# A change to a kernel

A Trainium2 kernel in raw Bass for eight cores. Each change is traced through the code before it is run; then its result is given, and at the end why.

## The inputs

From the reference program:

~~~python
D_MODEL = 1024
BATCH = 8
SEQ = 4096
DEPTH = 1
DA_HEADS = 4
DA_V_DIM = D_MODEL // (2 * DA_HEADS)
DA_HEAD_DIM = DA_V_DIM // 2
A_QK = DA_HEADS * 2 * DA_HEAD_DIM
A_V = DA_HEADS * DA_V_DIM
Q_BLOCK = 128
GLA_HEADS = 4
GLA_DV = D_MODEL // (2 * GLA_HEADS)
GLA_DK = GLA_DV // 2
B_QK = GLA_HEADS * GLA_DK
B_V = GLA_HEADS * GLA_DV
GLA_GATE_RANK = 16
GLA_TAU = 16.0
GLA_CHUNK = 64
RMS_EPS = 1e-6
SPLITS = (A_QK, A_QK, A_V, A_V,
          B_QK, B_QK, B_V, B_V, GLA_GATE_RANK,
          D_MODEL, D_MODEL)
D_IN = sum(SPLITS)
kernel_name = 'hybrid_diffattn_gla_gated_merge'
def setup_inputs(seed: int = 0) -> dict:
    key = jax.random.key(seed)
    ks = jax.random.split(key, 16)
    L = DEPTH
    nrm = jax.random.normal
    f32 = jnp.float32
    return {
        'x': nrm(ks[0], (BATCH, SEQ, D_MODEL), f32),
        'g_pre': 1.0 + 0.05 * nrm(ks[1], (L, D_MODEL), f32),
        'w_in': nrm(ks[2], (L, D_MODEL, D_IN), f32) * D_MODEL ** -0.5,
        'lam_q1': 0.1 * nrm(ks[3], (L, DA_HEAD_DIM), f32),
        'lam_k1': 0.1 * nrm(ks[4], (L, DA_HEAD_DIM), f32),
        'lam_q2': 0.1 * nrm(ks[5], (L, DA_HEAD_DIM), f32),
        'lam_k2': 0.1 * nrm(ks[6], (L, DA_HEAD_DIM), f32),
        'g_sub_a': 1.0 + 0.05 * nrm(ks[7], (L, DA_V_DIM), f32),
        'w_alpha': nrm(ks[8], (L, GLA_GATE_RANK, B_QK), f32) * GLA_GATE_RANK ** -0.5,
        'b_alpha': 0.1 * nrm(ks[9], (L, B_QK), f32),
        'g_sub_b': 1.0 + 0.05 * nrm(ks[10], (L, GLA_DV), f32),
        'w_up_a': nrm(ks[11], (L, A_V, D_MODEL), f32) * A_V ** -0.5,
        'w_up_b': nrm(ks[12], (L, B_V, D_MODEL), f32) * B_V ** -0.5,
        'w_out': nrm(ks[13], (L, D_MODEL, D_MODEL), f32) * D_MODEL ** -0.5,
        'g_post': 1.0 + 0.05 * nrm(ks[14], (L, D_MODEL), f32),
    }
~~~

## The kernel

This version passes the check below. Parts that the changes do not touch are left out, as marked.

~~~python
import math
from contextlib import ExitStack
import numpy as np
import ml_dtypes
import concourse.bass as bass
import concourse.mybir as mybir
from concourse.bass_utils import run_bass_kernel_spmd
F32 = mybir.dt.float32
BF16 = mybir.dt.bfloat16
I32 = mybir.dt.int32
AF = mybir.ActivationFunctionType
ALU = mybir.AluOpType
AX = mybir.AxisListType
S = 4096
D = 1024
T = 512
NT = S // T
DIN = 5648
EPS = 1e-6
LAM_INIT = 0.8 - 0.6 * math.exp(-0.3 * 0)
SLOPES = [2.0 ** (-8.0 * (h + 1) / 4) for h in range(4)]
C_QA, C_KA, C_VA, C_ZA, C_QB, C_VB, C_ZB, C_LR, C_GA, C_GB = 0, 512, 1024, 1536, 2048, 2560, 3072, 3584, 3600, 4624
W_QA, W_KA, W_VA, W_ZA, W_QK, W_VB, W_ZB, W_G, W_U, W_O = 0, 1, 2, 3, 4, 5, 6, 7, 11, 13
PLAIN_COL = {W_QA: C_QA, W_KA: C_KA, W_VA: C_VA, W_ZA: C_ZA, W_QK: C_QB, W_VB: C_VB, W_ZB: C_ZB}
NCHUNK = 15
EXP_SHIFT = 20.0
NORM_Q, NORM_K = 2.5, 160.0
UNDERFLOW = 104.0
REACH = [min(S, math.ceil((2.0 * math.sqrt(NORM_Q * NORM_K) + UNDERFLOW) / s / 128.0 + 127.0 / 128.0) - 1) for s in SLOPES]
ENGS = ("pe", "act", "dve", "pool", "sp")
SEM_LAT = 0.15
class _Buf:
    __slots__ = ("pool", "seq", "i", "users", "left", "before")
    def __init__(self, pool, seq):
        self.pool = pool
        self.seq = seq
        self.i = None
        self.users = []
        self.left = 0
        self.before = ()
# ... lines 41 to 43 left out
class _Prog:
    def __init__(self):
        self.ops = []
        self.last_writer = {}
        self.readers = {}
        self.stream = None
        self.work = {}
        self.early = {}
        self.pools, self.fifo, self.made, self.given, self.base, self.limit = {}, {}, {}, {}, {}, {}
    def pool(self, name, n, fifo=True, early=0):
        self.pools[name] = [None] * (n + early)
        self.base[name] = n
        self.limit[name] = None
        self.fifo[name] = fifo
        self.made[name] = 0
        self.given[name] = 0
    def close(self, name):
        self.limit[name] = self.made[name]
    def at(self, *stream):
        self.stream = stream
    def buf(self, pool):
        self.made[pool] += 1
        return _Buf(pool, self.made[pool] - 1)
    def op(self, alts, fn, reads=(), writes=(), dma=None, nbytes=0, mode=None, atom=None, claim=(), after=(), table=None):
        o = _Op()
        o.alts, o.fn, o.eng = alts, fn, None
        o.is_dma, o.nbytes = dma is not None, nbytes
        o.sem, o.val, o.needs_inc = dma, 0, o.is_dma
        o.idx, o.mode, o.atom, o.table = len(self.ops), mode, atom, table
        o.stream = self.stream
        o.prio = self.work.get(o.stream, 0.0)
        if "pe" in alts:
            self.work[o.stream] = o.prio + alts["pe"][0]
        o.succ, o.start, o.fin, o.ready = [], 0.0, 0.0, 0.0
        deps = {}
        for k in reads:
            w = self.last_writer.get(k)
            if w is not None:
                deps[w.idx] = (w, 0)
        for k in writes:
            for r in self.readers.get(k, ()):
                deps.setdefault(r.idx, (r, 1))
            w = self.last_writer.get(k)
            if w is not None and deps.get(w.idx, (w, 9))[1] != 0:
                deps[w.idx] = (w, 2)
        deps.pop(o.idx, None)
        o.deps = list(deps.values())
        pre = {}
        for k in after:
            for r in self.readers.get(k, ()):
                pre[r.idx] = r
            w = self.last_writer.get(k)
            if w is not None:
                pre[w.idx] = w
        o.pre = [r for i, r in pre.items() if i not in deps]
        o.bufs = []
        if self.early:
            for k in list(reads) + list(writes):
                b = k[0] if isinstance(k, tuple) else k
                if isinstance(b, _Buf) and b.pool in self.early:
                    self.readers.setdefault(self.early[b.pool], []).append(o)
        for k in list(reads) + list(writes) + list(claim):
            b = k[0] if isinstance(k, tuple) else k
            if isinstance(b, _Buf) and b not in o.bufs:
                o.bufs.append(b)
                b.users.append(o)
                b.left += 1
        for k in reads:
            self.readers.setdefault(k, []).append(o)
        for k in writes:
            self.last_writer[k] = o
            self.readers[k] = []
        self.ops.append(o)
        return o
# ... lines 118 to 142 left out
        def place(pool, n):
            late = self.limit[pool] is not None and self.given[pool] >= self.limit[pool]
            free_at = []
            for i, b in enumerate(pools[pool][:self.base[pool]] if late else pools[pool]):
                if b is None:
                    free_at.append((0.0, i))
                elif b.left == 0:
                    free_at.append((max(u.fin for u in b.users) + SEM_LAT, i))
            if len(free_at) <= n:
                return None, 0.0
            t, i = sorted(free_at)[n]
            return i, t
# ... lines 155 to 245 left out
    def report(self, avail):
        for nm, bs in self.pools.items():
            print(nm, [(b.seq, b.left, b.users[0].idx) if b else None for b in bs], "given", self.given[nm])
        for e in ENGS:
            for x in avail[e][:5]:
                print(e, x.idx, [(b.pool, b.seq, b.i) for b in x.bufs])
    def emit(self, block_engines, sem_of):
        ops = self.ops
        def waits(o, d, kind):
            if d.is_dma or d.eng != o.eng:
                return True
            return o.eng in ("act", "dve", "pool")
        for o in ops:
            for d, kind in o.deps:
                if not d.is_dma and waits(o, d, kind):
                    d.needs_inc = True
        cnt = dict.fromkeys(ENGS, 0)
# ... lines 263 to 274 left out
        for n, o in enumerate(ops):
            kn = known[o.eng]
            need = []
            for d in sorted((d for d, kind in o.deps if waits(o, d, kind)), key=lambda d: -at_issue[d.idx][0]):
                if kn.get(id(d.sem), 0) >= d.val:
                    continue
# ... lines 281 to 289 left out
            def body(e):
                for o in my_ops:
                    need = {}
                    for sem, v in waits_of[o.idx]:
                        need[id(sem)] = (sem, max(v, need.get(id(sem), (None, 0))[1]))
                    for sem, v in need.values():
                        e.wait_ge(sem, v)
                    ins = o.fn(e)
                    if o.needs_inc and ins is not None:
                        ins.then_inc(o.sem, 16 if o.is_dma else 1)
            return body
        for eng_name, deco in block_engines.items():
            deco(make(eng_name))
def _pe(n):
    return {"pe": (max(n / 2400.0 + 0.0025, 0.025), 0.17)}
def _dve(n, rate=1.0, scalars=0):
    return (0.068 + 0.06 * scalars + n / rate / 960.0, 0.095)
def _act(n, psum=False):
    return ((0.051 if psum else 0.093) + n / 1200.0, 0.115)
def _pool(n):
    return (0.25 + n / 350.0, 0.05)
def _build(ntiles=NT):
    nc = bass.Bass("TRN2", target_bir_lowering=False, dynamic_dma_scratch_size=1024)
    def din(name, shape, dt=F32):
        return nc.dram_tensor(name, shape, dt, kind="ExternalInput").ap()
    x = din("x", [S, D])
    w_in = din("w_in", [D, DIN])
    w_up = [din("w_up_a", [512, D]), din("w_up_b", [512, D])]
    w_out = din("w_out", [D, D])
    w_alpha = din("w_alpha", [16, 256])
    smalls_d = din("smalls", [128, 12])
    lamv_d = din("lamv", [128, 256])
    gpost_d = din("gpost", [128, D])
    ident_d = din("ident", [128, 128], BF16)
    tri_d = din("tri4", [128, 512], BF16)
    ef_d = din("eftab", [128, 8])
    rmask_d = din("resetmask", [128, 512], BF16)
    out = nc.dram_tensor("out", [S, D], F32, kind="ExternalOutput").ap()
    wsc = nc.dram_tensor("wsc", [NCHUNK, 128, 4096], BF16).ap()
    with ExitStack() as es:
        def SB(name, shape, dt):
            return es.enter_context(nc.sbuf_tensor("sb_" + name, shape, dt))
        def PSM(name, shape, dt):
            return es.enter_context(nc.psum_tensor("ps_" + name, shape, dt))
        KT = SB("KT", [128, 4, S], BF16)
        V = SB("V", [128, 4 * NT, 4, 130], BF16)
        NW = 3
        NWX = 1
        vx = V[:, 2 * NT:4 * NT, :, :].rearrange("p g h c -> p (g h c)")
        wbuf = [SB(f"wbuf{i}", [128, 4096], BF16) for i in range(NW)] + [None]
        wlr = SB("wlr", [128, 8, 128], BF16)
        walpha = SB("walpha", [128, 256], BF16)
        xr = [SB(f"xr{i}", [128, 1024], F32) for i in range(2)]
        xa = [SB(f"xa{i}", [128, 1024], F32) for i in range(2)] + xr
        hT = [SB(f"hT{i}", [128, 8, T], BF16) for i in range(2)]
        QT = [SB(f"QT{i}", [128, 4, T], BF16) for i in range(2)]
        szA = SB("szA", [128, 4, T], BF16)
# ... lines 347 to 352 left out
        wbuf[NW] = yT.rearrange("p a b -> p (a b)")
        hT.append(vx[:, 0:4096].rearrange("p (a b) -> p a b", a=8))
        gaT = [gaT, vx[:, 4096:6144].rearrange("p (a b) -> p a b", a=4)]
        gbT += [vx[:, 6144:8192].rearrange("p (a b) -> p a b", a=4)]
        NTMP = 5
        tmp = [SB(f"tmp{i}", [128, T], F32) for i in range(NTMP)]
        gl = SB("gl", [128, 2, T], F32)
        cum = SB("cum", [128, 2, T], F32)
        qtT = SB("qtT", [128, 2, 2, T], BF16)
# ... lines 362 to 364 left out
        gatedB = [SB(f"gatedB{i}", [128, T], BF16) for i in range(2)]
        lrT = SB("lrT", [128, T], BF16)
        state = SB("state", [128, 2, 128], F32)
        ste = SB("ste", [128, 2, 128], F32)
        stbf = SB("stbf", [128, 2, 128], BF16)
        eblast = SB("eblast", [128, 2, 4], F32)
        ATs = SB("ATs", [128, T], BF16)
        NPT = 4
        PT = [SB(f"PT{i}", [128, 2, T], BF16) for i in range(NPT)]
        NO = 4
        oaf = [SB(f"oaf{i}", [128, 128], F32) for i in range(NO)]
        otmp = [SB(f"otmp{i}", [128, 128], F32) for i in range(2)]
        ident = SB("ident", [128, 128], BF16)
        tri4 = SB("tri4", [128, T], BF16)
        eft = SB("eft", [128, 8], F32)
        rmask = SB("rmask", [128, T], BF16)
        gpost = SB("gpost", [128, D], F32)
        smalls = SB("smalls", [128, 12], F32)
        scq = SB("scq", [128, 8], F32)
        scu = SB("scu", [128, 2], F32)
        lams = SB("lams", [128, 8], F32)
        mhalf = SB("mhalf", [128, 4], F32)
        nbal = SB("nbal", [128, 2], F32)
        NST = 4
        statA, statF, statB, statE = ([SB(f"stat{c}{i}", [128, 12], F32) for i in range(NST)] for c in "AFBE")
        ones = SB("ones", [128, 128], BF16)
        blk = SB("blk", [128, 2], BF16)
        nrm = SB("nrm", [128, 2, 16], F32)
        nok = SB("nok", [128, 32], F32)
        ncnt = SB("ncnt", [128, 2], F32)
        ncb = SB("ncb", [128, 2], BF16)
        flag = SB("flag", [128, 2], I32)
        lamv = tmp[0][:, 0:256]
        lamt = tmp[0][:, 256:384]
        wlr_st = tmp[1][:, 0:128].rearrange("p (kc c) -> p kc c", kc=8)
        walpha_st = tmp[1][0:16, 128:384]
        NSTG = 8
        stg = [KT[:, i // 2, 2048 + (i % 2) * 1024:2048 + (i % 2 + 1) * 1024].bitcast(F32) for i in range(NSTG)]
        qk = PSM("qk", [128, 4, 512], F32)
        acc = [PSM(f"acc{i}", [128, 512], F32) for i in range(2)]
        NPG = 2
        pg = [PSM(f"pg{i}", [128, 512], F32) for i in range(NPG)]
        sems = {}
        def sem_of(name):
            if name not in sems:
                sems[name] = es.enter_context(nc.semaphore("s_" + name))
            return sems[name]
# ... lines 412 to 414 left out
        def program(sparse):
            P = _Prog()
            for nm, n in (("pg", NPG), ("w", NW), ("xa", 2), ("xr", 2), ("hb", 2), ("tmp", NTMP), ("PT", NPT), ("oaf", NO), ("otmp", 2),
                          ("statA", NST), ("statF", NST), ("statB", NST), ("statE", NST), ("stg", NSTG - 4), ("gatedB", 2)):
                P.pool(nm, n, nm not in ("pg", "tmp"), {"w": NWX, "xa": 2, "hb": 4, "stg": 4}.get(nm, 0))
            def hx(t):
                return 2 if t == 0 else t % 2
            def yx(t):
                return 1 if t == 1 else 0
            def yv(t, j):
                return KT[:, 2 + j // 4, 2048 + (j % 4) * T:2048 + (j % 4 + 1) * T] if t == 1 else yT[:, j, :]
            def gx(t):
                return 1 if t == 0 else 0
            def ptr(b):
                return pg[b.i][:, :].bitcast(BF16).rearrange("p (n c) -> p n c", c=128)
            def load(fn_out, src, sem, writes, nbytes, reads=()):
                return P.op({"sp": (0.38, 0.0)}, lambda e: e.dma_start(out=fn_out(), in_=src), reads=reads, writes=writes, dma=sem,
                            nbytes=nbytes)
            def copy(out_f, in_f, reads, writes, n, psum=True, bf_in=False, engs=("dve", "act")):
                alts = {}
                if "dve" in engs:
                    alts["dve"] = _dve(n, (2.0 if bf_in else 1.0) if psum else 2.0)
                if "act" in engs:
                    alts["act"] = _act(n, psum)
                if "pool" in engs:
                    alts["pool"] = _pool(n)
                def fn(e):
                    if e is nc.scalar:
                        return e.activation(out=out_f(), in_=in_f(), func=AF.Copy)
                    return e.tensor_copy(out=out_f(), in_=in_f())
                return P.op(alts, fn, reads=reads, writes=writes)
            def mm(out_f, lhsT, rhs, start, stop, n, reads, writes, mode="full", atom=None, claim=(), after=(), **kw):
                lf = lhsT if callable(lhsT) else (lambda: lhsT)
                rf = rhs if callable(rhs) else (lambda: rhs)
                return P.op(_pe(n), lambda e: e.matmul(out=out_f(), lhsT=lf(), rhs=rf(), start=start, stop=stop, **kw),
                            reads=reads, writes=writes, mode=mode, atom=atom, claim=claim, after=after)
            def transpose(out_f, in_f, reads, writes, after=()):
                return P.op(_pe(128), lambda e: e.transpose(out=out_f(), in_=in_f(), identity=ident[:]), reads=list(reads) + ["ident"],
                            writes=writes, mode="full", after=after)
            def dma_transpose(out_f, in_f, reads, writes, nbytes):
                return P.op({"sp": (0.38, 0.0)}, lambda e: e.dma_start_transpose(out=out_f(), in_=in_f()), reads=reads, writes=writes,
                            dma=lambda: "tr_" + writes[0], nbytes=2 * nbytes)
            consts = ((ident[:], ident_d, "ident", 0), (smalls[:], smalls_d, "smalls", 0),
                      (eft[:], ef_d, "eft", 1), (lamv, lamv_d, "lamv", 1), (walpha_st, w_alpha, "wast", 1), (tri4[:], tri_d, "tri4", 1),
                      (rmask[:], rmask_d, "rmask", 1),
                      (wlr_st, w_in[:, C_LR:C_LR + 16].rearrange("(kc p) c -> p kc c", p=128), "wlrst", 1), (gpost[:], gpost_d, "gpost", 2))
            for n in range(3):
                P.at((-3, -0.95, -0.3)[n], 0)
                keys = []
                for dst, src, key, m in consts:
                    if m == n:
                        load(lambda dst=dst: dst, src, lambda n=n: f"cst{n}", [key], 60000)
                        keys.append(key)
                for k in keys:
                    P.last_writer[k] = P.ops[-1]
            P.at(-0.95, 0)
            setup = {"lamv": P.buf("tmp"), "w": P.buf("tmp")}
            b_lam, b_w = setup["lamv"], setup["w"]
            b_lam.i, b_w.i = 0, 1
            P.pools["tmp"][0], P.pools["tmp"][1] = b_lam, b_w
            def small(eng, n, fn, reads, writes):
                return P.op({eng: _pool(n) if eng == "pool" else (_act(n) if eng == "act" else _dve(n))}, fn, reads=reads, writes=writes)
            small("pool", 4, lambda e: e.memset(mhalf[:], -0.5), [], ["mhalf"])
            small("pool", 256, lambda e: e.memset(state[:], 0.0), [], ["state"])
            small("pool", 128, lambda e: e.memset(stbf[:], 0.0), [], ["stbf"])
            if sparse:
                small("pool", 128, lambda e: e.memset(ones[:], 1.0), [], ["ones"])
                small("pool", 32, lambda e: e.memset(nrm[:], 0.0), [], ["nrm0", "nrm1"])
                for m in range(2):
                    for mm_ in range(2):
                        small("dve", 1, lambda e, m=m, mm_=mm_: e.memset(blk[64 * m:64 * m + 64, mm_:mm_ + 1], float(m == mm_)), [], [f"blk{m}{mm_}"])
            small("pool", 1024, lambda e: e.memset(qtT[:], 0.0), [], ["qtT0", "qtT1"])
            def v_ef(half):
                for par in range(2):
                    vv = V[:, half * 2 * NT:(half + 1) * 2 * NT, :, 128].rearrange("p (g two) h -> p g two h", two=2)[:, :, par, :]
                    small("dve", 64, lambda e, vv=vv, par=par: e.tensor_copy(out=vv, in_=eft[:, par * 4:par * 4 + 4].unsqueeze(1).to_broadcast([128, NT, 4])),
                          ["eft"], [f"Vef{half}{par}"] + ([f"hT2_{s}" for s in range(4)] + [f"gaT1{s}" for s in range(4)] + [f"gbT2{s}" for s in range(4)] if half else []))
            v_ef(0)
            small("dve", 64, lambda e: e.tensor_tensor(out=lamt[:, 0:64], in0=lamv[:, 0:64], in1=lamv[:, 64:128], op=ALU.mult),
                  ["lamv", b_lam], ["lamt0"])
            small("dve", 64, lambda e: e.tensor_tensor(out=lamt[:, 64:128], in0=lamv[:, 128:192], in1=lamv[:, 192:256], op=ALU.mult),
                  ["lamv", b_lam], ["lamt1"])
            small("dve", 128, lambda e: e.reduce_sum(out=lams[:, 0:2], in_=lamt.rearrange("p (a b) -> p a b", a=2), axis=AX.X),
                  ["lamt0", "lamt1", b_lam], ["lams01"])
            small("act", 2, lambda e: e.activation(out=lams[:, 2:4], in_=lams[:, 0:2], func=AF.Exp), ["lams01"], ["lams23"])
            small("dve", 1, lambda e: e.tensor_tensor(out=lams[:, 4:5], in0=lams[:, 3:4], in1=lams[:, 2:3], op=ALU.subtract), ["lams23"], ["nlam0"])
            small("dve", 1, lambda e: e.tensor_scalar(out=lams[:, 5:6], in0=lams[:, 4:5], scalar1=-LAM_INIT, scalar2=None, op0=ALU.add),
                  ["nlam0"], ["nlam"])
            small("dve", 2, lambda e: e.tensor_scalar(out=nbal[:], in0=smalls[:, 10:12], scalar1=-1.0, scalar2=None, op0=ALU.mult),
                  ["smalls"], ["nbal"])
            small("dve", 8, lambda e: e.tensor_scalar(out=scq[:], in0=smalls[:, 0:8], scalar1=0.125, scalar2=None, op0=ALU.mult), ["smalls"], ["scq"])
            small("dve", 1, lambda e: e.tensor_scalar(out=scu[:, 0:1], in0=smalls[:, 8:9], scalar1=(1.0 - LAM_INIT) * 0.5, scalar2=None, op0=ALU.mult),
                  ["smalls"], ["scu0"])
            small("dve", 1, lambda e: e.tensor_scalar(out=scu[:, 1:2], in0=smalls[:, 9:10], scalar1=0.5, scalar2=None, op0=ALU.mult), ["smalls"], ["scu1"])
            small("pool", 512, lambda e: e.memset(wlr[:], 0.0), [], ["wlr"])
            small("pool", 256, lambda e: e.memset(walpha[:], 0.0), [], ["walpha"])
            small("dve", 256, lambda e: e.tensor_copy(out=walpha[0:16, :], in_=walpha_st), ["wast", b_w], ["walpha"])
            small("dve", 128, lambda e: e.tensor_tensor(out=wlr[:, :, 0:16], in0=wlr_st, in1=smalls[:, 0:8].unsqueeze(2).to_broadcast([128, 8, 16]), op=ALU.mult),
                  ["wlrst", "smalls", b_w], ["wlr"])
            def fill(t):
                P.at(t, t + 1, "fill")
            converted = set()
            WB = [-0.2] * 3 + [0.5] * 4 + [2.2] * 8
            def piece(w, k, c, src, rearr, scale, skey):
                b = P.buf("stg")
                P.op({"sp": (0.38, 0.0)}, lambda e: e.dma_start(out=stg[b.i] if rearr is None else stg[b.i].rearrange("p (a c) -> p a c", a=rearr), in_=src),
                     writes=[b], dma=lambda: f"stg{b.i}", nbytes=262144, claim=[w])
                def fn(e):
                    dst = wbuf[w.i][:, k * 512:(k + 1) * 512]
                    if e is nc.scalar:
                        return e.activation(out=dst, in_=stg[b.i], func=AF.Copy, scale=scale)
                    return e.tensor_scalar(out=dst, in0=stg[b.i], scalar1=scale, scalar2=None, op0=ALU.mult)
                P.op({"dve": _dve(512, 2.0, 1), "act": (0.6, 0.115), "pool": (1.2, 0.05)}, fn, reads=[b, "stgdone"] + skey, writes=[(w, k)])
            def acquire(c):
                if c not in converted:
                    return convert(c)
                w = P.buf("w")
                P.op({"sp": (0.38, 0.0)}, lambda e: e.dma_start(out=wbuf[w.i][:, :], in_=wsc[c]), reads=[f"wsc{c}"],
                     writes=[(w, k) for k in range(8)], dma=lambda: f"wld{w.i}", nbytes=1 << 20)
                return w
            def convert(c, stretch=None):
# ... lines 536 to 557 left out
                return w
            def group(b, n, reads, lhs, rhs, count=512, claim=(), after=(), out_f=None, last=(), mode="full"):
                for kc in range(n):
                    mm(out_f or (lambda: pg[b.i][:, :]), lambda kc=kc: lhs(kc), lambda kc=kc: rhs(kc), kc == 0, kc == n - 1, count,
                       reads if kc in (0, n - 1) else [], [b] + (list(last) if kc == n - 1 else []), mode=mode, claim=claim if kc == 0 else (),
                       after=after if kc == 0 else ())
            def wk(w):
                return [(w, k) for k in range(8)]
            def fm(w, t, col, b, claim=(), after=(), last=()):
                group(b, 8, wk(w) + [f"hT{hx(t)}_{s}" for s in range(4)], lambda kc: wbuf[w.i][:, kc * 512 + col:kc * 512 + col + 128],
                      lambda kc: hT[hx(t)][:, kc, :], claim=claim, after=after, last=last)
            def tm(w, t, s, b, claim=(), after=()):
                group(b, 8, wk(w) + [f"hT{hx(t)}_{s}"], lambda kc: hT[hx(t)][:, kc, s * 128:(s + 1) * 128],
                      lambda kc: wbuf[w.i][:, kc * 512:(kc + 1) * 512], claim=claim, after=after)
            def stage_a(t):
                P.at(t - 0.6, t - 0.15, "a") if t > 1 else P.at((-2, -0.5)[t], (-1, -0.3)[t], "a")
                for s in range(4):
# ... lines 575 to 588 left out
                    if t > 1:
                        dma_transpose(lambda t=t, s=s: hT[hx(t)][:, :, s * 128:(s + 1) * 128], lambda h=h: hb[h.i][:, :], [h], [f"hT{hx(t)}_{s}"], 262144)
                        continue
                    b = P.buf("pg")
                    for kc in range(8):
                        transpose(lambda kc=kc, b=b: ptr(b)[:, kc, :], lambda kc=kc, h=h: hb[h.i][:, kc * 128:(kc + 1) * 128], [h], [b],
                                  after=[f"hT{hx(t)}_{s}"])
                    copy(lambda t=t, s=s: hT[hx(t)][:, :, s * 128:(s + 1) * 128], lambda b=b: ptr(b), [b], [f"hT{hx(t)}_{s}"], 1024, bf_in=True)
            def silu(w, t, s, dst, key):
                b, z = P.buf("pg"), P.buf("tmp")
                tm(w, t, s, b, claim=[z], after=[f"{key}{s}"])
                P.op({"act": _act(512, True)}, lambda e: e.activation(out=tmp[z.i][:], in_=pg[b.i][:], func=AF.Tanh, scale=0.5), table="tanh", reads=[b], writes=[z])
                P.op({"dve": _dve(512)}, lambda e: e.scalar_tensor_tensor(out=dst[:, s, :], in0=tmp[z.i][:], scalar=1.0, in1=pg[b.i][:], op0=ALU.add,
                                                                         op1=ALU.mult), reads=[b, z], writes=[f"{key}{s}"])
            def b_qa(w, t):
                for j in range(4):
                    b = P.buf("pg")
                    fm(w, t, j * 128, b, after=[f"QT{t % 2}_{j}"])
                    copy(lambda j=j: QT[t % 2][:, j, :], lambda b=b: pg[b.i][:], [b], [f"QT{t % 2}_{j}"], 512)
                norms(0, lambda j: QT[t % 2][:, j, :], [f"QT{t % 2}_{j}" for j in range(2)])
            def norms(of, src, keys):
                if not sparse:
                    return
                z, b = P.buf("tmp"), P.buf("pg")
                sq = lambda: tmp[z.i][:].bitcast(BF16).rearrange("p (j c) -> p j c", j=2)
                for j in range(2):
                    P.op({"pool": (1.3, 0.1)}, lambda e, j=j: e.tensor_tensor(out=sq()[:, j, :], in0=src(j), in1=src(j), op=ALU.mult),
                         reads=[keys[j]], writes=[(z, j)])
                for n in range(8):
                    mm(lambda n=n: pg[b.i][:, 2 * n:2 * n + 2], lambda n=n: sq()[:, n // 4, (n % 4) * 128:(n % 4 + 1) * 128], blk[:], True, True, 64,
                       [(z, 0), (z, 1), "blk00", "blk01", "blk10", "blk11"], [b], claim=[z])
                P.op({"dve": _dve(16)}, lambda e: e.tensor_tensor(out=nrm[:, of, :], in0=nrm[:, of, :], in1=pg[b.i][:, 0:16], op=ALU.max),
                     reads=[b, f"nrm{of}"], writes=[f"nrm{of}"])
            def verdict():
                for of, bound in enumerate((NORM_Q, NORM_K)):
                    P.op({"dve": _dve(16)}, lambda e, of=of, bound=bound: e.tensor_scalar(
                        out=nok[:, of * 16:of * 16 + 16], in0=nrm[:, of, :], scalar1=bound, scalar2=None, op0=ALU.is_le),
                        reads=[f"nrm{of}"], writes=[f"nok{of}"])
                P.op({"dve": _dve(32)}, lambda e: e.reduce_sum(out=ncnt[:], in_=nok[:].rearrange("p (a b) -> p a b", a=2), axis=AX.X),
                     reads=["nok0", "nok1"], writes=["ncnt"])
                P.op({"dve": _dve(2)}, lambda e: e.tensor_copy(out=ncb[:], in_=ncnt[:]), reads=["ncnt"], writes=["ncb"])
                b = P.buf("pg")
                mm(lambda: pg[b.i][:, 0:2], ones[:], ncb[:], True, True, 64, ["ones", "ncb"], [b])
                P.op({"dve": _dve(2)}, lambda e: e.tensor_scalar(out=ncnt[:], in0=pg[b.i][:, 0:2], scalar1=2048.0, scalar2=None, op0=ALU.not_equal),
                     reads=[b], writes=["ncnt"])
                P.op({"dve": _dve(1)}, lambda e: e.tensor_tensor(out=flag[:, 0:1], in0=ncnt[:, 0:1], in1=ncnt[:, 1:2], op=ALU.max),
                     reads=["ncnt"], writes=["flag"])
            def b_ka(w, t):
                for j in range(4):
                    b = P.buf("pg")
                    fm(w, t, j * 128, b)
                    copy(lambda j=j: KT[:, j, t * T:(t + 1) * T], lambda b=b: pg[b.i][:], [b], [f"KT{j}_{t}"] + (["stgdone"] + [f"yT1_{i}" for i in range(8)] if t == 4 else []), 512)
                norms(1, lambda j: KT[:, j, t * T:(t + 1) * T], [f"KT{j}_{t}" for j in range(2)])
                if sparse and t == ntiles - 1:
                    verdict()
            def b_va(w, t):
                if t == 4:
                    v_ef(1)
                for s in range(4):
                    b = P.buf("pg")
                    tm(w, t, s, b)
                    g = 4 * t + s
                    P.op({"dve": _dve(512)}, lambda e, g=g, b=b: e.tensor_tensor(
                        out=V[:, g, :, 0:128], in0=pg[b.i][:].rearrange("p (h c) -> p h c", h=4),
                        in1=eft[:, (g % 2) * 4:(g % 2) * 4 + 4].unsqueeze(2).to_broadcast([128, 4, 128]), op=ALU.mult),
                        reads=[b, "eft", f"Vef{g // (2 * NT)}{g % 2}"], writes=[f"V{g}"])
            def stage_batt(t, ws):
                for i, (c, f) in enumerate(((W_QA, b_qa), (W_KA, b_ka), (W_VA, b_va))):
                    if i == len(ws):
                        ws.append(acquire(c))
                    f(ws[i], t)
            def stage_za(t):
                w = acquire(W_ZA)
                for s in range(4):
                    silu(w, t, s, szA, "szA")
            def stage_glaproj(t):
                w = acquire(W_VB)
                for s in range(4):
                    b = P.buf("pg")
                    tm(w, t, s, b, after=[f"vb{s}"])
                    copy(lambda s=s: vb[:, s, :], lambda b=b: pg[b.i][:], [b], [f"vb{s}"], 512)
                P.at(t + 0.3, t + 0.5, "g")
                b = P.buf("pg")
                group(b, 8, ["wlr"] + [f"hT{hx(t)}_{s}" for s in range(4)], lambda kc: wlr[:, kc, :], lambda kc: hT[hx(t)][:, kc, :],
                      after=["lrT"], out_f=lambda b=b: pg[b.i][:, :])
                copy(lambda: lrT[:, :], lambda b=b: pg[b.i][:, :], [b], ["lrT"], 512)
                for c in range(2):
                    b = P.buf("pg")
                    mm(lambda b=b: pg[b.i][:], walpha[:, c * 128:(c + 1) * 128], lrT[:, :], True, True, 512, ["walpha", "lrT"], [b], after=[f"gl{c}"])
                    P.op({"act": (0.57, 0.115)}, lambda e, c=c, b=b: e.activation(out=gl[:, c, :], in_=pg[b.i][:], func=AF.Exp, scale=-1.0,
                                                                                  bias=nbal[:, c:c + 1]), reads=[b, "nbal"], writes=[f"gl{c}"])
                P.op({"act": _act(1024)}, lambda e: e.activation(out=gl[:, :, :], in_=gl[:, :, :], func=AF.Ln, bias=1.0, scale=1.0), table="ln",
                     reads=["gl0", "gl1"], writes=["gl0", "gl1"])
                for c in range(2):
                    P.op({"dve": (1.12, 0.095)}, lambda e, c=c: e.tensor_tensor_scan(out=cum[:, c, :], data0=rmask[:, :], data1=gl[:, c, :], initial=0.0,
                                                                               op0=ALU.mult, op1=ALU.add), reads=[f"gl{c}", "rmask"], writes=[f"cum{c}"])
                P.op({"act": _act(1024)}, lambda e: e.activation(out=gl[:, :, :], in_=cum[:, :, :], func=AF.Exp, scale=-1.0 / 16.0),
                     reads=["cum0", "cum1"], writes=["gl0", "gl1"])
                P.op({"act": _act(1024)}, lambda e: e.activation(out=cum[:, :, :], in_=cum[:, :, :], func=AF.Exp, scale=1.0 / 16.0),
                     reads=["cum0", "cum1"], writes=["cum0", "cum1"])
                P.op({"dve": _dve(8)}, lambda e: e.tensor_copy(out=eblast[:], in_=gl[:, :, :].rearrange("p c (s j) -> p c s j", j=128)[:, :, :, 127]),
                     reads=["gl0", "gl1"], writes=["eblast"])
                fill(t)
                w = acquire(W_QK)
# ... lines 693 to 759 left out
            def stage_att(t):
# ... lines 761 to 763 left out
                for h, u in units:
                    U = 2 * t + u
# ... lines 766 to 780 left out
                pts = {}
                def qk_slot(n, half, atom, other=None):
                    (h, u, diag), segs, _ = slots[n]
                    q0 = u * 256
# ... lines 785 to 806 left out
                        def tri(e):
                            v = PT[pt.i][:].rearrange("p m (b c) -> p m b c", c=128)[:, :, 0:4:2, :]
                            return e.affine_select(out=v, in_=v, pattern=[[0, 2], [0, 2], [1, 128]], compare_op=ALU.is_ge, fill=0.0, base=0,
                                                   channel_multiplier=-1)
# ... lines 811 to 851 left out
                def to_gat(a):
                    dma_transpose(lambda: gaT[gx(t)][:, :, a * 128:(a + 1) * 128], lambda: gatedA[:, a, :], [f"gA{a}_{x}" for x in range(4)],
                                  [f"gaT{gx(t)}{a}"] + (["hbdone"] if t == 0 else []), 131072)
# ... lines 855 to 860 left out
            def stage_e(ts, phase):
                fill(phase)
                wg = wu = None
                for j in range(8):
                    if j % 2 == 0:
                        wg = acquire(W_G + j // 2)
                    if j % 4 == 0:
                        wu = acquire(W_U + j // 4)
                    for t in ts:
                        e_column(t, j, wg, wu)
# ... lines 871 to 937 left out
            for t in range(ntiles + 1):
# ... lines 939 to 956 left out
                if 1 <= t and t + 1 < ntiles:
                    stage_a(t + 1)
                    fill(t)
                    stage_batt(t + 1, [])
            P.op({"sp": (0.05, 0.0)}, lambda e: None, reads=[f"out{g}" for g in range(4 * ntiles)] + [f"wsc{c}" for c in range(NCHUNK)], writes=["end"])
            P.schedule()
            return P
        fast, full = program(True), program(False)
        _build.span = fast.span
        with nc.Block() as block:
            fast.emit({"pe": block.tensor, "act": block.scalar, "dve": block.vector, "pool": block.gpsimd, "sp": block.sync}, sem_of)
        away = nc.values_load(flag[0:1, 0:1], skip_runtime_bounds_check_because="it is compared with zero alone")
        with nc.If(away):
            with nc.Block() as block:
                full.emit({"pe": block.tensor, "act": block.scalar, "dve": block.vector, "pool": block.gpsimd, "sp": block.sync},
                          lambda name: sem_of("g_" + name))
        nc.end_ifs()
        _build.sbuf_left = nc.sbuf_bytes_remaining
    return nc
def _host_consts():
    bf = ml_dtypes.bfloat16
    k = np.arange(128)[:, None]
    q = np.arange(128)[None, :]
    tri = (q >= k).astype(np.float32)
    ef = np.zeros((128, 8), np.float32)
    for par in range(2):
        for h in range(4):
            ef[:, par * 4 + h] = np.exp(SLOPES[h] * (np.arange(128) + 128.0 * par - 255.0))
    rmask = np.ones((128, 512), np.float32)
    rmask[:, ::128] = 0.0
    return {
        "ident": np.eye(128, dtype=np.float32).astype(bf),
        "tri4": np.tile(tri, (1, 4)).astype(bf),
        "eftab": ef,
        "resetmask": rmask.astype(bf),
    }
_CACHE = {}
def kernel(x, g_pre, w_in, lam_q1, lam_k1, lam_q2, lam_k2, g_sub_a, w_alpha, b_alpha, g_sub_b, w_up_a, w_up_b, w_out, g_post):
    f = np.float32
    x = np.asarray(x, f)
    if "nc" not in _CACHE:
        _CACHE["nc"] = _build()
    nc = _CACHE["nc"]
    smalls = np.zeros((128, 12), f)
    smalls[:, 0:8] = np.asarray(g_pre, f)[0].reshape(8, 128).T
    smalls[:, 8] = np.asarray(g_sub_a, f)[0]
    smalls[:, 9] = np.asarray(g_sub_b, f)[0]
    smalls[:, 10:12] = np.asarray(b_alpha, f)[0].reshape(2, 128).T
    lamv = np.concatenate([np.asarray(v, f)[0] for v in (lam_q1, lam_k1, lam_q2, lam_k2)])[None, :].repeat(128, 0)
    shared = {
        "w_in": np.ascontiguousarray(np.asarray(w_in, f)[0]),
        "w_up_a": np.ascontiguousarray(np.asarray(w_up_a, f)[0]),
        "w_up_b": np.ascontiguousarray(np.asarray(w_up_b, f)[0]),
        "w_out": np.ascontiguousarray(np.asarray(w_out, f)[0]),
        "w_alpha": np.ascontiguousarray(np.asarray(w_alpha, f)[0]),
        "smalls": smalls,
        "lamv": np.ascontiguousarray(lamv),
        "gpost": np.ascontiguousarray(np.asarray(g_post, f)[0][None, :].repeat(128, 0)),
    }
    shared.update(_host_consts())
    in_maps = [dict(shared, x=np.ascontiguousarray(x[b])) for b in range(8)]
    res = run_bass_kernel_spmd(nc, in_maps, core_ids=list(range(8)))
    return np.stack([res.results[b]["out"] for b in range(8)], axis=0).astype(np.float32)
~~~

## The check

Each version is built for the chip and then run in the instruction-level simulator with its race detector on. The run must end, and the outputs must be finite and agree with the reference within bounds. A version can fail by a data race, a semaphore race, a deadlock, NaN or inf, wrong values, a read of memory that it has not written, or a refusal by the build. The simulator fills memory that was never written with NaN and refuses most reads of bytes that still belong to an earlier tile.

## Change 1, to the kernel above

~~~diff
--- before.py
+++ after.py
@@ -316,13 +316,13 @@
     w_in = din("w_in", [D, DIN])
     w_up = [din("w_up_a", [512, D]), din("w_up_b", [512, D])]
     w_out = din("w_out", [D, D])
-    w_alpha = din("w_alpha", [16, 256])
+    w_alpha = din("w_alpha", [128, 256])
     smalls_d = din("smalls", [128, 12])
     lamv_d = din("lamv", [128, 256])
     gpost_d = din("gpost", [128, D])
-    ident_d = din("ident", [128, 128], BF16)
+    ident_d = din("ident", [128, 160], BF16)
     tri_d = din("tri4", [128, 512], BF16)
-    ef_d = din("eftab", [128, 8])
+    ef_d = din("eftab", [128, 9])
     rmask_d = din("resetmask", [128, 512], BF16)
     out = nc.dram_tensor("out", [S, D], F32, kind="ExternalOutput").ap()
     wsc = nc.dram_tensor("wsc", [NCHUNK, 128, 4096], BF16).ap()
@@ -337,7 +337,7 @@
         NWX = 1
         vx = V[:, 2 * NT:4 * NT, :, :].rearrange("p g h c -> p (g h c)")
         wbuf = [SB(f"wbuf{i}", [128, 4096], BF16) for i in range(NW)] + [None]
-        wlr = SB("wlr", [128, 8, 128], BF16)
+        wlr = SB("wlr", [128, 8, 32], BF16)
         walpha = SB("walpha", [128, 256], BF16)
         xr = [SB(f"xr{i}", [128, 1024], F32) for i in range(2)]
         xa = [SB(f"xa{i}", [128, 1024], F32) for i in range(2)] + xr
@@ -374,9 +374,9 @@
         NO = 4
         oaf = [SB(f"oaf{i}", [128, 128], F32) for i in range(NO)]
         otmp = [SB(f"otmp{i}", [128, 128], F32) for i in range(2)]
-        ident = SB("ident", [128, 128], BF16)
+        ident = SB("ident", [128, 160], BF16)
         tri4 = SB("tri4", [128, T], BF16)
-        eft = SB("eft", [128, 8], F32)
+        eft = SB("eft", [128, 9], F32)
         rmask = SB("rmask", [128, T], BF16)
         gpost = SB("gpost", [128, D], F32)
         smalls = SB("smalls", [128, 12], F32)
@@ -388,16 +388,16 @@
         NST = 4
         statA, statF, statB, statE = ([SB(f"stat{c}{i}", [128, 12], F32) for i in range(NST)] for c in "AFBE")
         ones = SB("ones", [128, 128], BF16)
-        blk = SB("blk", [128, 2], BF16)
-        nrm = SB("nrm", [128, 2, 16], F32)
-        nok = SB("nok", [128, 32], F32)
-        ncnt = SB("ncnt", [128, 2], F32)
+        nrm = SB("nrm", [128, NT], F32)
+        nok = SB("nok", [128, NT], F32)
+        ncnt = SB("ncnt", [128, 1], F32)
         ncb = SB("ncb", [128, 2], BF16)
         flag = SB("flag", [128, 2], I32)
         lamv = tmp[0][:, 0:256]
         lamt = tmp[0][:, 256:384]
         wlr_st = tmp[1][:, 0:128].rearrange("p (kc c) -> p kc c", kc=8)
-        walpha_st = tmp[1][0:16, 128:384]
+        walpha_st = tmp[1][:, 128:384]
+        sq = gl.rearrange("p c t -> p (c t)").bitcast(BF16).rearrange("p (j t) -> p j t", j=4)
         NSTG = 8
         stg = [KT[:, i // 2, 2048 + (i % 2) * 1024:2048 + (i % 2 + 1) * 1024].bitcast(F32) for i in range(NSTG)]
         qk = PSM("qk", [128, 4, 512], F32)
@@ -449,7 +449,7 @@
                 return P.op(_pe(n), lambda e: e.matmul(out=out_f(), lhsT=lf(), rhs=rf(), start=start, stop=stop, **kw),
                             reads=reads, writes=writes, mode=mode, atom=atom, claim=claim, after=after)
             def transpose(out_f, in_f, reads, writes, after=()):
-                return P.op(_pe(128), lambda e: e.transpose(out=out_f(), in_=in_f(), identity=ident[:]), reads=list(reads) + ["ident"],
+                return P.op(_pe(128), lambda e: e.transpose(out=out_f(), in_=in_f(), identity=ident[:, 0:128]), reads=list(reads) + ["ident"],
                             writes=writes, mode="full", after=after)
             def dma_transpose(out_f, in_f, reads, writes, nbytes):
                 return P.op({"sp": (0.38, 0.0)}, lambda e: e.dma_start_transpose(out=out_f(), in_=in_f()), reads=reads, writes=writes,
@@ -479,10 +479,7 @@
             small("pool", 128, lambda e: e.memset(stbf[:], 0.0), [], ["stbf"])
             if sparse:
                 small("pool", 128, lambda e: e.memset(ones[:], 1.0), [], ["ones"])
-                small("pool", 32, lambda e: e.memset(nrm[:], 0.0), [], ["nrm0", "nrm1"])
-                for m in range(2):
-                    for mm_ in range(2):
-                        small("dve", 1, lambda e, m=m, mm_=mm_: e.memset(blk[64 * m:64 * m + 64, mm_:mm_ + 1], float(m == mm_)), [], [f"blk{m}{mm_}"])
+                small("pool", 2, lambda e: e.memset(ncb[:], 0.0), [], ["ncb"])
             small("pool", 1024, lambda e: e.memset(qtT[:], 0.0), [], ["qtT0", "qtT1"])
             def v_ef(half):
                 for par in range(2):
@@ -507,8 +504,7 @@
                   ["smalls"], ["scu0"])
             small("dve", 1, lambda e: e.tensor_scalar(out=scu[:, 1:2], in0=smalls[:, 9:10], scalar1=0.5, scalar2=None, op0=ALU.mult), ["smalls"], ["scu1"])
             small("pool", 512, lambda e: e.memset(wlr[:], 0.0), [], ["wlr"])
-            small("pool", 256, lambda e: e.memset(walpha[:], 0.0), [], ["walpha"])
-            small("dve", 256, lambda e: e.tensor_copy(out=walpha[0:16, :], in_=walpha_st), ["wast", b_w], ["walpha"])
+            small("dve", 256, lambda e: e.tensor_copy(out=walpha[:], in_=walpha_st), ["wast", b_w], ["walpha"])
             small("dve", 128, lambda e: e.tensor_tensor(out=wlr[:, :, 0:16], in0=wlr_st, in1=smalls[:, 0:8].unsqueeze(2).to_broadcast([128, 8, 16]), op=ALU.mult),
                   ["wlrst", "smalls", b_w], ["wlr"])
             def fill(t):
@@ -605,42 +601,43 @@
                     b = P.buf("pg")
                     fm(w, t, j * 128, b, after=[f"QT{t % 2}_{j}"])
                     copy(lambda j=j: QT[t % 2][:, j, :], lambda b=b: pg[b.i][:], [b], [f"QT{t % 2}_{j}"], 512)
-                norms(0, lambda j: QT[t % 2][:, j, :], [f"QT{t % 2}_{j}" for j in range(2)])
-            def norms(of, src, keys):
-                if not sparse:
-                    return
-                z, b = P.buf("tmp"), P.buf("pg")
-                sq = lambda: tmp[z.i][:].bitcast(BF16).rearrange("p (j c) -> p j c", j=2)
-                for j in range(2):
-                    P.op({"pool": (1.3, 0.1)}, lambda e, j=j: e.tensor_tensor(out=sq()[:, j, :], in0=src(j), in1=src(j), op=ALU.mult),
-                         reads=[keys[j]], writes=[(z, j)])
-                for n in range(8):
-                    mm(lambda n=n: pg[b.i][:, 2 * n:2 * n + 2], lambda n=n: sq()[:, n // 4, (n % 4) * 128:(n % 4 + 1) * 128], blk[:], True, True, 64,
-                       [(z, 0), (z, 1), "blk00", "blk01", "blk10", "blk11"], [b], claim=[z])
-                P.op({"dve": _dve(16)}, lambda e: e.tensor_tensor(out=nrm[:, of, :], in0=nrm[:, of, :], in1=pg[b.i][:, 0:16], op=ALU.max),
-                     reads=[b, f"nrm{of}"], writes=[f"nrm{of}"])
+            def squares(t):
+                srcs = [(QT[t % 2][:, j, :], f"QT{t % 2}_{j}") for j in range(2)] + [(KT[:, j, t * T:(t + 1) * T], f"KT{j}_{t}") for j in range(2)]
+                for n, (src, key) in enumerate(srcs):
+                    P.op({"pool": (1.3, 0.1)}, lambda e, n=n, src=src: e.tensor_tensor(out=sq[:, n, :], in0=src, in1=src, op=ALU.mult),
+                         reads=[key], writes=[f"gl{n // 2}"])
+            def decay(t):
+                b = P.buf("pg")
+                keys = [f"hT{hx(t)}_{s}" for s in range(4)] + ["wlr"] + (["ident", "gl0", "gl1"] if sparse else [])
+                rounds = 3 if sparse else 2
+                for r in range(rounds):
+                    for j in range(4):
+                        last = j == 3
+                        lhs, rhs = (wlr[:, 4 * r + j, :], hT[hx(t)][:, 4 * r + j, :]) if r < 2 else (ident[:, 128:160], sq[:, j, :])
+                        P.op({"pe": (512 / 2400.0 + 0.0025 if last else 0.004, 0.17)},
+                             lambda e, lhs=lhs, rhs=rhs, j=j, r=r, b=b: e.matmul(
+                                 out=pg[b.i][32 * j:32 * j + 32, :], lhsT=lhs, rhs=rhs, start=r == 0, stop=r == rounds - 1,
+                                 tile_position=(0, 32 * j), skip_group_check=True),
+                             reads=keys, writes=[b], mode="col32", atom=("decay", t), after=["lrT"] if r == j == 0 else [])
+                copy(lambda: lrT[:, :], lambda b=b: pg[b.i][:, :], [b], ["lrT"], 512)
+                if sparse:
+                    P.op({"dve": _dve(512)}, lambda e, b=b: e.reduce_max(out=nrm[:, t:t + 1], in_=pg[b.i][:, :], axis=AX.X), reads=[b, "lrT"], writes=[f"nrm{t}"])
+                    if t == ntiles - 1:
+                        verdict()
             def verdict():
-                for of, bound in enumerate((NORM_Q, NORM_K)):
-                    P.op({"dve": _dve(16)}, lambda e, of=of, bound=bound: e.tensor_scalar(
-                        out=nok[:, of * 16:of * 16 + 16], in0=nrm[:, of, :], scalar1=bound, scalar2=None, op0=ALU.is_le),
-                        reads=[f"nrm{of}"], writes=[f"nok{of}"])
-                P.op({"dve": _dve(32)}, lambda e: e.reduce_sum(out=ncnt[:], in_=nok[:].rearrange("p (a b) -> p a b", a=2), axis=AX.X),
-                     reads=["nok0", "nok1"], writes=["ncnt"])
-                P.op({"dve": _dve(2)}, lambda e: e.tensor_copy(out=ncb[:], in_=ncnt[:]), reads=["ncnt"], writes=["ncb"])
+                P.op({"dve": _dve(8)}, lambda e: e.tensor_scalar(out=nok[:], in0=nrm[:], scalar1=eft[:, 8:9], scalar2=None, op0=ALU.is_le),
+                     reads=["eft"] + [f"nrm{t}" for t in range(ntiles)], writes=["nok"])
+                P.op({"dve": _dve(8)}, lambda e: e.reduce_sum(out=ncnt[:], in_=nok[:], axis=AX.X), reads=["nok"], writes=["ncnt"])
+                P.op({"dve": _dve(1)}, lambda e: e.tensor_copy(out=ncb[:, 0:1], in_=ncnt[:]), reads=["ncnt"], writes=["ncb"])
                 b = P.buf("pg")
                 mm(lambda: pg[b.i][:, 0:2], ones[:], ncb[:], True, True, 64, ["ones", "ncb"], [b])
-                P.op({"dve": _dve(2)}, lambda e: e.tensor_scalar(out=ncnt[:], in0=pg[b.i][:, 0:2], scalar1=2048.0, scalar2=None, op0=ALU.not_equal),
-                     reads=[b], writes=["ncnt"])
-                P.op({"dve": _dve(1)}, lambda e: e.tensor_tensor(out=flag[:, 0:1], in0=ncnt[:, 0:1], in1=ncnt[:, 1:2], op=ALU.max),
-                     reads=["ncnt"], writes=["flag"])
+                P.op({"dve": _dve(1)}, lambda e: e.tensor_scalar(out=flag[:, 0:1], in0=pg[b.i][:, 0:1], scalar1=128.0 * NT, scalar2=None, op0=ALU.not_equal),
+                     reads=[b], writes=["flag"])
             def b_ka(w, t):
                 for j in range(4):
                     b = P.buf("pg")
                     fm(w, t, j * 128, b)
                     copy(lambda j=j: KT[:, j, t * T:(t + 1) * T], lambda b=b: pg[b.i][:], [b], [f"KT{j}_{t}"] + (["stgdone"] + [f"yT1_{i}" for i in range(8)] if t == 4 else []), 512)
-                norms(1, lambda j: KT[:, j, t * T:(t + 1) * T], [f"KT{j}_{t}" for j in range(2)])
-                if sparse and t == ntiles - 1:
-                    verdict()
             def b_va(w, t):
                 if t == 4:
                     v_ef(1)
@@ -668,10 +665,9 @@
                     tm(w, t, s, b, after=[f"vb{s}"])
                     copy(lambda s=s: vb[:, s, :], lambda b=b: pg[b.i][:], [b], [f"vb{s}"], 512)
                 P.at(t + 0.3, t + 0.5, "g")
-                b = P.buf("pg")
-                group(b, 8, ["wlr"] + [f"hT{hx(t)}_{s}" for s in range(4)], lambda kc: wlr[:, kc, :], lambda kc: hT[hx(t)][:, kc, :],
-                      after=["lrT"], out_f=lambda b=b: pg[b.i][:, :])
-                copy(lambda: lrT[:, :], lambda b=b: pg[b.i][:, :], [b], ["lrT"], 512)
+                if sparse:
+                    squares(t)
+                decay(t)
                 for c in range(2):
                     b = P.buf("pg")
                     mm(lambda b=b: pg[b.i][:], walpha[:, c * 128:(c + 1) * 128], lrT[:, :], True, True, 512, ["walpha", "lrT"], [b], after=[f"gl{c}"])
@@ -978,14 +974,18 @@
     k = np.arange(128)[:, None]
     q = np.arange(128)[None, :]
     tri = (q >= k).astype(np.float32)
-    ef = np.zeros((128, 8), np.float32)
+    ef = np.full((128, 9), 3e38, np.float32)
+    for j in range(4):
+        ef[32 * j + 16:32 * j + 18, 8] = (NORM_Q, NORM_Q, NORM_K, NORM_K)[j]
+    head = np.zeros((128, 32), np.float32)
+    head[:64, 16] = head[64:, 17] = 1.0
     for par in range(2):
         for h in range(4):
             ef[:, par * 4 + h] = np.exp(SLOPES[h] * (np.arange(128) + 128.0 * par - 255.0))
     rmask = np.ones((128, 512), np.float32)
     rmask[:, ::128] = 0.0
     return {
-        "ident": np.eye(128, dtype=np.float32).astype(bf),
+        "ident": np.concatenate([np.eye(128, dtype=np.float32), head], axis=1).astype(bf),
         "tri4": np.tile(tri, (1, 4)).astype(bf),
         "eftab": ef,
         "resetmask": rmask.astype(bf),
@@ -1002,13 +1002,16 @@
     smalls[:, 8] = np.asarray(g_sub_a, f)[0]
     smalls[:, 9] = np.asarray(g_sub_b, f)[0]
     smalls[:, 10:12] = np.asarray(b_alpha, f)[0].reshape(2, 128).T
+    walpha = np.zeros((128, 256), f)
+    for j in range(4):
+        walpha[32 * j:32 * j + 16] = np.asarray(w_alpha, f)[0]
     lamv = np.concatenate([np.asarray(v, f)[0] for v in (lam_q1, lam_k1, lam_q2, lam_k2)])[None, :].repeat(128, 0)
     shared = {
         "w_in": np.ascontiguousarray(np.asarray(w_in, f)[0]),
         "w_up_a": np.ascontiguousarray(np.asarray(w_up_a, f)[0]),
         "w_up_b": np.ascontiguousarray(np.asarray(w_up_b, f)[0]),
         "w_out": np.ascontiguousarray(np.asarray(w_out, f)[0]),
-        "w_alpha": np.ascontiguousarray(np.asarray(w_alpha, f)[0]),
+        "w_alpha": walpha,
         "smalls": smalls,
         "lamv": np.ascontiguousarray(lamv),
         "gpost": np.ascontiguousarray(np.asarray(g_post, f)[0][None, :].repeat(128, 0)),
~~~

### Trace

1. The hunks, in order.
- DRAM inputs: `w_alpha` [128,256], `ident` [128,160], `eftab` [128,9].
- `wlr` shrinks to [128,8,32].
- SBUF `ident` [128,160], `eft` [128,9].
- `blk` goes; `nrm`, `nok` [128,8], `ncnt` [128,1]; `walpha_st` spans 128 partitions; `sq` is a bf16 view [128,4,512] of `gl`.
- `transpose` uses `ident[:, 0:128]`.
- Setup: memsets of `nrm` and `blk` go; a memset of `ncb` is added.
- The `walpha` memset goes; the copy fills all of `walpha`.
- `norms` is replaced by `squares` (Pool, into `gl`) and `decay` (column-tiled matmuls into one `pg` bank); `verdict` is rewritten and called from `decay`.
- `stage_glaproj` calls `squares` and `decay`.
- Host tables: `ef` column 8, `head`, replicated `walpha`.

2. Shapes and space. `gl` holds 2×512×4 = 4096 bytes per partition; as bf16 that is 2048 elements, 4×512. Rows n=0,1 of `sq` cover bytes 0..2047 (`gl[:,0,:]`, key `gl0`); n=2,3 cover 2048..4095 (`gl1`). This matches `writes=[f"gl{n // 2}"]`. `wlr` drops from 2048 to 512 bytes, `ident` grows by 64, `eft` by 4, so SBUF use falls.

3. Setup writers. `walpha_st = tmp[1][:, 128:384]` is [128,256], the shape of the new DRAM tensor, and is disjoint from `wlr_st` in columns 0:128. The load is keyed `wast`; the copy reads `["wast", b_w]` and writes all 128 partitions. The removed memset carried only a write-after-write edge to that copy. `wlr` is still zeroed whole, then columns 0:16 are filled; 16:32 stay zero. `ncb` is zeroed, column 0 is written in `verdict` (a kind-2 dependence on the Pool memset, cross-engine, so waited), and the matmul reads both columns. `nrm` has no memset now: column t is written under `nrm{t}` for t = 0..7, and `verdict` reads all eight keys, recorded after the write at t = 7. The driver loop is partly left out; `t == ntiles - 1` firing last rests on tiles being issued in order. No unwritten byte is read here.

4. Are the sources of `squares(t)` valid? It reads `QT{t%2}_0,1` and `KT0_t`, `KT1_t`. `stage_batt(t + 1, [])` is recorded at the end of trip t, so tile t+1 is projected before trip t+1, and during trip t it writes the other parity `QT[(t+1)%2]`. `QT[t%2]` is overwritten by `b_qa(t+2)`, recorded at the end of trip t+1; its copy writes the key `squares` read, so it gets a write-after-read edge. The lines that place `stage_glaproj` and tiles 0 and 1 are left out. The operands are bf16 in SBUF, legal for Pool, as in the removed `norms`.

5. Is `gl` free when `squares` writes it? The previous tile's last writer is the Exp with `writes=["gl0", "gl1"]`; its readers (the `eblast` copy among the printed ones) are listed under those keys, and n=0 and n=2 take edges to all of them. n=1 then waits on n=0, since `waits` returns true for same-engine Pool pairs. Every matmul of `decay` reads `gl0`, `gl1`, whose last writers are n=1 and n=3, which follow n=0 and n=2. The later `activation(out=gl[:, c, :], ... Exp)` writes `gl{c}` and so waits for those matmuls. Both directions are closed by keys.

6. PSUM accumulation in `decay`. Round 0 issues four matmuls with `start=True` at partitions 0:32, 32:64, 64:96, 96:128 of one bank, chunks kc = 0..3. Round 1 adds kc = 4..7; round 2 adds `ident[:, 128:160]` against `sq[:, j, :]` with `stop`. Does a later `start` wipe an earlier group? The Trainium skill (PSUM — Partial Sum Buffer) states that a first matmul clears bits only over the bank on the quadrants it writes, and that groups in different quadrants are independent. M = 32 is exactly one quadrant. It also allows different column tiles in one bank at once; all twelve use row position 0 with K = 128. `tile_position=(0, 32 * j)` equals the output's start partition. Each quadrant gets 512 fp32 columns, one bank, and all 128 partitions are written before the copy. In the non-sparse program `rounds = 2` and `stop` falls on r = 1. How `schedule` treats `mode="col32"` and `atom` is left out; the write-after-write chain on `b` gives the order in the printed lines, and matmuls complete in program order.

7. Values. Quadrant j, rows 0..15, holds the partial low-rank product of chunks j and 4+j; round 2 adds zero there, since `head` columns 0..15 are zero. Rows 16 and 17 get zero from `wlr` and then the sums of squares over partitions 0..63 and 64..127. Rows 18..31 are zero. The next matmul contracts `walpha` with `lrT` over 128 partitions: rows 32j..32j+15 hold `w_alpha`, so the four partials are summed, and rows 32j+16..32j+31 are zero, which removes the finite norms. The only numerical change is four bf16 roundings instead of one, ahead of a log-sigmoid divided by 16; that is of the size already present.

8. Two readers of the bank. `copy` into `lrT` may land on ScalarE and `reduce_max` is on VectorE; two engines reading the same bank and quadrant together would collide. The reduce lists `reads=[b, "lrT"]`, and the last writer of `lrT` is that copy, so the reduce waits for its completion whichever engine runs it. Both list `b`, so the slot is handed on only when `b.left == 0`; the edges for slot reuse are in the left-out `schedule`. The next tile's copy writes `lrT` after the reduce and the two `walpha` matmuls by write-after-read. No collision follows.

9. `verdict`. `eft[:, 8:9]` is an fp32 pointer scalar: 2.5 on partitions 16, 17, 48, 49 (j = 0, 1, the Q squares), 160 on 80, 81, 112, 113 (K), 3e38 elsewhere. Partition 16 of tile 0 holds the largest squared norm of the first 64 features of `QT[0][:, 0, :]` over 512 tokens, the quantity `norms` bounded. With all within bounds `ncnt` is 8 per partition, exact in bf16, and the `ones` matmul gives 128×8 = 1024 = `128.0 * NT`; the old constant was 128×16 = 2048 for sixteen columns. `flag[:, 0:1]` becomes 0, an int32 output of a VectorE compare read by `values_load`. If a bound were exceeded, the full program would run and rewrite its own constants. Columns 0:8 of `ef` are overwritten in the host loop, so `v_ef` and `b_va` see the same table.

10. Slots. `decay` takes one `pg` buffer as the removed group did; `verdict` takes a second after the first one's last users are recorded, so neither holds one while needing the other. `norms` took a `tmp` and a `pg` per call; both demands vanish. New edges all point to earlier recorded operations, so no cycle arises among keys.

11. Weighing. No printed line shows a missing writer, an unordered access or a wrong count. The riskiest new access is the `reduce_max` on the bank that the copy also reads, closed by `reads=[b, "lrT"]`; next come the four interleaved groups, kept apart by `out=pg[b.i][32 * j:32 * j + 32, :]`. The residual doubt lies in the builder's handling of `tile_position` and in the left-out scheduler. The forecast is that the version passes.

Verdict before the run: it passes the check (chance of passing: 80 in 100).

### Result

The version passed the check. It also gave the right result on a Trainium2 chip.

## Why change 1 passed

A near version failed with a data race:

~~~text
PsumBankConflict: PSUM bank conflict (core 0): DVE READ(ps_pg1) and the earlier Activation READ(ps_pg1) both use PSUM bank 7, partitions 0-31, and nothing orders them: the earlier instruction is Activation instruction #96 and engine DVE is only synchronized with Activation instructions through #94.
Prior Instruction I-10908 : ACT Activation out=[dt.bfloat16@sb_lrT_set:[[512, 128], [1, 512]]] in=[dt.float32@ps_pg1_set:[[512, 128], [1, 512]], 0, 1, 0] func=ActivationFunctionType.Copy  update:S[s_act]++1
[cut]
~~~

From that version to this one:

~~~diff
--- before.py
+++ after.py
@@ -622,5 +622,5 @@
                 copy(lambda: lrT[:, :], lambda b=b: pg[b.i][:, :], [b], ["lrT"], 512)
                 if sparse:
-                    P.op({"dve": _dve(512)}, lambda e, b=b: e.reduce_max(out=nrm[:, t:t + 1], in_=pg[b.i][:, :], axis=AX.X), reads=[b], writes=[f"nrm{t}"])
+                    P.op({"dve": _dve(512)}, lambda e, b=b: e.reduce_max(out=nrm[:, t:t + 1], in_=pg[b.i][:, :], axis=AX.X), reads=[b, "lrT"], writes=[f"nrm{t}"])
                     if t == ntiles - 1:
                         verdict()
~~~

The most fragile new place is in `decay`, where one `pg` bank gets two readers: the `copy` into `lrT`, which may run on VectorE or ScalarE, and the new `reduce_max` on VectorE.

The rule comes from the Trainium skill (PSUM — Partial Sum Buffer): two engines on one bank and quadrant at once collide, read against read included. The message enforces the same rule.

In the code, `op` draws an edge from a read only to the key's last writer. Two reads of `b` therefore both wait on the last matmul and not on each other. The near version had `reads=[b]`. Its message names that situation: I-10908, the Activation Copy from `ps_pg1` into `sb_lrT`, is Activation instruction #96, while DVE was synchronized only through #94. The DVE instruction is cut from the message; it is likely the `reduce_max`, the one line that differs.

With `reads=[b, "lrT"]` the copy becomes a dependence as last writer of `lrT`, and `waits` returns true across engines and for a VectorE pair, so the reduce starts after the copy completes. The earlier kernel had no such pair on this `pg` buffer: the copy was its sole reader.

The four interleaved groups hold because each writes its own quadrant, `pg[b.i][32 * j:32 * j + 32, :]`. The chip run gave the right result as well.

The trace in hindsight. Step 8 decided it: it named the two readers and the closing key `"lrT"`, the very line the near version lacked. The counts hold on recount: 4096 bytes in `gl`, `wlr` 2048 to 512 bytes, 128×8 = 1024, bounds on partitions 16, 17, 48, 49, 80, 81, 112, 113. Steps 3 and 4 rested on the left-out driver loop, steps 6 and 8 on the left-out `schedule`, and step 7 on an estimate of the bf16 rounding. The pass and the chip run settle those doubts and the one on `tile_position`. Whether the fallback program ran is not shown.

To carry over. When a change adds a second reader to a PSUM bank and the dependence tracker links reads only to writers, check that a key written by the first reader appears in the second reader's reads whenever the two can land on different engines.
